# A change to a kernel

A Trainium2 kernel in raw Bass. Each change is traced through the code before it is run; then its result is given, and at the end why.

## The inputs

From the reference program:

~~~python
D_MODEL = 1024
BATCH = 1
SEQ = 256
DEPTH = 2
CHUNK = 64
Q_BLOCK = 128
NORM_EPS = 1e-6
N_MIXERS = 2
N_GDN_LAYERS = (DEPTH + 1) // 2
N_MLA_LAYERS = DEPTH // 2
GDN_K_HEADS = D_MODEL // 128
GDN_V_HEADS = 2 * GDN_K_HEADS
GDN_HEAD_K = 128
GDN_HEAD_V = 128
GDN_CONV = 4
GDN_KEY_DIM = GDN_K_HEADS * GDN_HEAD_K
GDN_VAL_DIM = GDN_V_HEADS * GDN_HEAD_V
GDN_CONV_DIM = 2 * GDN_KEY_DIM + GDN_VAL_DIM
GDN_IN_DIM = GDN_CONV_DIM + GDN_VAL_DIM + 2 * GDN_V_HEADS
MLA_HEADS = D_MODEL // 128
MLA_Q_RANK = 3 * D_MODEL // 8
MLA_KV_RANK = D_MODEL // 4
MLA_NOPE = 128
MLA_ROPE = 64
MLA_V = 128
MLA_IN_DIM = MLA_Q_RANK + MLA_KV_RANK + MLA_ROPE
ROPE_BASE = 10000.0
D_FF = -(-8 * D_MODEL // (3 * 256)) * 256
HEAD_DIM = 64
ROPE_THETA = 10000.0
BLOCK = 128
NEG_INF = -1e30
DA_HEADS = D_MODEL // (2 * HEAD_DIM)
DA_QK = DA_HEADS * 2 * HEAD_DIM
DA_V = DA_HEADS * 2 * HEAD_DIM
WINDOW = 128
SW_HEADS = D_MODEL // HEAD_DIM
SW_KV_HEADS = 4
SW_GROUP = SW_HEADS // SW_KV_HEADS
def setup_inputs(seed=0):
    out = dict(first_inputs(seed))
    for name, value in second_inputs(seed + 1).items():
        if name != "x":
            out[name + "_2"] = value
    return out
def setup_inputs(seed=0):
    import zlib
    import numpy as np
    out = dict(_drawn_inputs(seed))
    spreads = {}
    factors = {'gdn_out_norm': 2.866,
     'mla_q_norm': 8.0,
     'mla_kv_norm': 6.503,
     'ffn_norm_2': 3.323,
     'da_q_norm_2': 5.159,
     'da_k_norm_2': 5.117,
     'da_subln_2': 3.762,
     'kv_norm_2': 8.0,
     'k_norm_2': 8.0,
     'sw_q_norm_2': 8.0,
     'sw_sinks_2': 24.132}
    for name, (base, spread) in spreads.items():
        noise = np.random.default_rng([zlib.crc32(name.encode()), seed]).standard_normal(out[name].shape)
        drawn = base * np.exp(spread * noise) if base else spread * noise
        out[name] = __import__('jax').numpy.asarray(drawn.astype(out[name].dtype))
    for name, factor in factors.items():
        out[name] = (out[name] * factor).astype(out[name].dtype)
    return out
~~~

## The kernel

This version passes the check below. Parts that the changes do not touch are left out, as marked.

~~~python
from contextlib import ExitStack
import math
import concourse.bass as bass
from concourse import mybir
F32 = mybir.dt.float32
F32R = mybir.dt.float32r
I32 = mybir.dt.int32
BF16 = mybir.dt.bfloat16
ALU = mybir.AluOpType
ACT = mybir.ActivationFunctionType
AX_X = mybir.AxisListType.X
P = 128
SEQ = 256
T = SEQ // P
# ... lines 15 to 21 left out
KH, VH, GD = 8, 16, 128
QKV = (2 * KH + VH) * GD
VAL = VH * GD
QKV_TILES = QKV // P
TAPS = 4
GH = 4
GROUPS = VH // GH
GA = GH // 2
GROUP_TILES = 2 * GA + GH
LEVELS = 7
STEPS = (LEVELS - 1) // 2
# ... lines 33 to 52 left out
for _name, _cols in [("gdn_a_log", VH), ("gdn_dt_bias", VH), ("da_lambda_2", 4 * HD), ("da_q_norm_2", 2 * HD), ("da_k_norm_2", 2 * HD),
# ... lines 54 to 60 left out
for _name, _cols in [("ident", P), ("cum", P), ("ones", P), ("incl", P), ("level", LEVELS * P),
# ... lines 62 to 65 left out
class Signals:
    def __init__(self, sem):
        self.x_loaded = [sem(f"x_loaded{t}") for t in range(T)]
        self.gates_loaded = sem("gates_loaded")
        self.angles_loaded = sem("angles_loaded")
        self.levels_loaded = sem("levels_loaded")
        self.late_loaded = sem("late_loaded")
        self.rows_loaded = sem("rows_loaded")
        self.stored = sem("stored")
        self.seeded = sem("seeded")
        self.table_psum = sem("table_psum")
        self.table_ready = sem("table_ready")
        self.angles = sem("angles")
        self.rope_ready = sem("rope_ready")
        self.act_step = sem("act_step")
        self.dve_step = sem("dve_step")
        self.pool_step = sem("pool_step")
        self.w_hi = sem("w_hi")
        self.w_lo = sem("w_lo")
        self.piece_used = sem("piece_used")
        self.hi = sem("hi")
        self.ffn_hi = sem("ffn_hi")
        self.ffn_prod = sem("ffn_prod")
        self.ffn_mm = sem("ffn_mm")
        self.ffn_tp = sem("ffn_tp")
        self.xT_psum = sem("xT_psum")
        self.xg_ready = sem("xg_ready")
        self.h_hi = sem("h_hi")
        self.h_lo = sem("h_lo")
        self.ssq_done = sem("ssq_done")
        self.rs_done = sem("rs_done")
        self.y_ready = sem("y_ready")
        self.out_ready = sem("out_ready")
        self.ba_psum = sem("ba_psum")
        self.qup_psum = sem("qup_psum")
        self.kvup_psum = sem("kvup_psum")
        self.lat_hi = sem("lat_hi")
        self.x_ready = sem("x_ready")
        self.sq_done = sem("sq_done")
        self.inv_done = sem("inv_done")
        self.rstd_done = sem("rstd_done")
        self.hn_v = sem("hn_v")
        self.sums = sem("sums")
        self.half_sum = sem("half_sum")
        self.tp_psum = sem("tp_psum")
        self.tp_v = sem("tp_v")
        self.tp_a = sem("tp_a")
        self.ffn_sg = sem("ffn_sg")
        self.ffn_act = sem("ffn_act")
        self.conv_done = sem("conv_done")
        self.silu_done = sem("silu_done")
# ... lines 117 to 124 stand in the diff
        self.gl_ready = sem("gl_ready")
        self.gcum_psum = sem("gcum_psum")
        self.gcum_ready = sem("gcum_ready")
        self.eg_ready = sem("eg_ready")
        self.kq_psum = sem("kq_psum")
        self.kq_sq = sem("kq_sq")
        self.beta_ready = sem("beta_ready")
        self.scales_ready = sem("scales_ready")
        self.gb_psum = sem("gb_psum")
        self.diff_ready = sem("diff_ready")
        self.dexp_ready = sem("dexp_ready")
        self.d_ready = sem("d_ready")
        self.kk_psum = sem("kk_psum")
        self.qk_psum = sem("qk_psum")
        self.at_ready = sem("at_ready")
        self.qk_ready = sem("qk_ready")
        self.y0_ready = sem("y0_ready")
        self.gx_psum = sem("gx_psum")
        self.gx_ready = sem("gx_ready")
        self.steps_summed = sem("steps_summed")
        self.p_psum = sem("p_psum")
        self.p_ready = sem("p_ready")
        self.q_psum = sem("q_psum")
        self.less_ready = sem("less_ready")
        self.w_psum = sem("w_psum")
        self.w_ready = sem("w_ready")
        self.r_psum = sem("r_psum")
        self.gy_ready = sem("gy_ready")
        self.v_psum = sem("v_psum")
        self.vt_ready = sem("vt_ready")
        self.u_psum = sem("u_psum")
        self.vd_ready = sem("vd_ready")
        self.s_psum = sem("s_psum")
        self.s_ready = sem("s_ready")
        self.ks_psum = sem("ks_psum")
        self.qs_psum = sem("qs_psum")
        self.qs_read = sem("qs_read")
        self.r_ready = sem("r_ready")
        self.vn1_ready = sem("vn1_ready")
        self.o_psum = sem("o_psum")
        self.g_end = sem("g_end")
        self.og_sq = sem("og_sq")
        self.og_ready = sem("og_ready")
        self.og_psum = sem("og_psum")
        self.og_hi = sem("og_hi")
        self.og_lo = sem("og_lo")
        self.kr_copied = sem("kr_copied")
        self.kr_ready = sem("kr_ready")
        self.lss_done = sem("lss_done")
# ... lines 174 to 208 left out
    def __init__(self, sem, name, rounds, scale, masks, dv, by=None):
# ... lines 210 to 219 left out
        self.eng, self.sem, self.n, self.turn = eng, sem, 0, 0
# ... lines 221 to 224 left out
    def wait(self):
        self.eng.wait_ge(self.sem, self.turn + self.n)
    def begin(self, i, per):
        self.start, self.per = self.n, per
# ... lines 229 to 233 left out
def program(nc, a, out):
    with ExitStack() as ctx:
        def sb(name, cols, dt=F32, rows=P):
            return ctx.enter_context(nc.sbuf_tensor(name, [rows, cols], dt))
        def sem(name):
            return ctx.enter_context(nc.semaphore(name))
        s = Signals(sem)
        psum = ctx.enter_context(nc.psum_tensor("psum", [P, 8 * HALF], F32))
        B = [psum[:, i * HALF:(i + 1) * HALF] for i in range(8)]
# ... lines 243 to 274 left out
        def const(name):
            at, cols = CONST[name]
            return consts[:, at:at + cols]
        ident, ones = const("ident"), const("ones")
        LEVEL_AT, MASKS_AT = CONST["level"][0], CONST["mask_mla"][0]
# ... lines 280 to 316 left out
        a_ba = add([piece(a["gdn_w_in"], 0, KC, QKV + VAL, 2 * VH)])
# ... lines 318 to 327 left out
        a_gout = add_projection(a["gdn_w_out"], VH)
# ... lines 329 to 374 left out
            return g_x[:, t, 0:GH // 2, :].rearrange("p q (e n) -> p (q e) n", e=2)
        g_p = take(T, GH, P)
        cv = take(4, SEQ)
        ba_rows = cell(SEQ)
        ba = cell(T * 2 * VH).rearrange("p (t n) -> p t n", t=T)
        beta = cell(T * VH).rearrange("p (t n) -> p t n", t=T)
        gl = cell(T * VH).rearrange("p (t n) -> p t n", t=T)
        gcum = cell(T * VH).rearrange("p (t n) -> p t n", t=T)
        ed0 = cell(VH)
        neg_eg1, eg1 = cell(VH), cell(VH)
        tmp32 = [cell(T * VH).rearrange("p (t n) -> p t n", t=T) for _ in range(3)]
        kq_ssq = [cell(2 * T * GA) for _ in range(2)]
        kq_root = [cell(2 * T * GA) for _ in range(2)]
        k_len, k_inv, q_inv = ([cell(T * GA) for _ in range(2)] for _ in range(3))
        beta_k = [cell(T * GH) for _ in range(2)]
        oss, oss_root = ([cell(T * GH) for _ in range(2)] for _ in range(2))
        l_cat = view(arena, 0, T, LAT)
        l_kr2 = view(arena, 1408, T, 2, ROPE)
        l_krT = view(arena, 1664, SEQ)
        l_qr = view(arena, 1920, T, LH, ROPE)
        l_qnT = view(arena, 2944, LH, SEQ)
        l_knT = view(arena, 4992, LH, SEQ)
        l_v = view(arena, 7040, T, LH, 129)
        l_cqT = view(parts, 9104, 2, QR // P, SEQ)
        l_ckvT = view(parts, 10640, 2, KVR // P, SEQ)
        l_squares = view(work, 2048, T, QR + KVR)
        l_qrT = view(work, 7936, LH // 2, SEQ)
        lss, lat_rs = cell(2 * T), cell(2 * T)
        at_o = view(work, 0, T, D)
        at_oT = view(parts, 0, 2, 8, SEQ)
        at_s = view(work, 5632, 2, 2, 3 * P)
        at_pT = view(work, 7168, 2, 3 * P)
        at_maps = view(work, 4096, T, 2, P)
        nmax, esum, erecs = ([cell(4).rearrange("p (t j) -> p t j", t=T) for _ in range(2)] for _ in range(3))
        esink = [cell(4).rearrange("p (t j) -> p t j", t=T) for _ in range(4)]
        scratch = view(work, 6400, 4096)
        qk_sq = view(work, 6400, 2, T, HALF)
        rot = view(work, 8448, 4, T, HALF // 2)
        d_qk = view(arena, 0, T, 2048)
        d_v = view(arena, 4096, T, DA_HEADS, 129)
        d_qT = view(arena, 6160, 8, SEQ)
        d_kT = view(arena, 8208, 8, SEQ)
        w_k = view(arena, 4096, T, SW_KV, HD)
        w_v = view(arena, 4608, T, SW_KV, HD + 1)
        w_k2 = view(arena, 5128, T, SW_KV, 2, HD)
        w_qT = view(arena, 6152, 8, SEQ)
        w_q = view(arena, 8200, T, D)
        w_kT = view(arena, 10248, SW_KV, SEQ)
        sw_squares = view(work, 2048, 3, T, HALF)
        q_by = cell(T * 16).rearrange("p (t n) -> p t n", t=T)
# ... lines 425 to 430 stand in the diff
        posf = cell(4)
        rotary = view(work, 11264, 3, 2 * T, 32)
        ang, turn_, m1 = rotary[:, 0, :, :], rotary[:, 1, :, :], rotary[:, 2, :, :]
        def masks_of(at, heads):
            return const("level")[:, at * P:(at + 1) * P].unsqueeze(1).to_broadcast([P, heads, P])
        def per_head(vec, n=GD):
            return vec.unsqueeze(2).to_broadcast([P, vec.shape[1], n])
        def by_head(flat):
            return flat.rearrange("p (h n) -> p h n", h=GH)
        def both(v):
            return v.rearrange("p t h n -> p (t h) n")
        def g_step(g, step, t):
            return (g * STEPS + step) * T + t + 1
        def later_blocks(v, step, first):
            n = 2 << (2 * step)
            if len(v.shape) == 2:
                return v.rearrange("p (b m) -> p b m", m=4 * n)[:, :, first * n:4 * n]
            return v.rearrange("p h (b m) -> p h b m", m=4 * n)[:, :, :, first * n:4 * n]
        def packed(flat, step, first):
            n = 2 << (2 * step)
            cols = P * (4 - first) // 4
            return flat[:, 0:GH * cols].rearrange("p (h b m) -> p h b m", h=GH, m=(4 - first) * n)
        def tile_bank(i):
            return B[(6, 7, 5)[i % 3] if i < 7 else 6 + i % 2][:, 0:SEQ]
        def kv_latents():
            return [(l_ckvT[:, :, n, :], 4, n * SEQ, gain("mla_kv_norm", n)) for n in range(KVR // P)]
        def q_latents():
            return [(l_cqT[:, :, n, :], 4 + n // 2, (n % 2) * SEQ, gain("mla_q_norm", n)) for n in range(QR // P)]
        NORM_GAINS = {0: ("norm_mix", 0), 1: ("norm_ffn", 0), 2: ("norm_mix", 8), 3: ("norm_ffn", 8),
                      5: ("attn_norm_2", 0), 6: ("ffn_norm_2", 0), 7: ("attn_norm_2", 8), 8: ("ffn_norm_2", 8)}
        TURN = {k: n for n, k in enumerate(sorted(NORM_GAINS)[1:])}
        GAINED = {k: n for n, k in enumerate(k for k in TURN if k != 7)}
        WEIGHT_GAINS = {n0 + r: [GAIN_AT[name] + row + 2 * (r % 4) + q for q in range(2)]
                        for n0, count, name, row in ((a_kv, 4, "kv_norm_2", 0), (a_swq, 8, "attn_norm_2", 8)) for r in range(count)}
        MAGIC = 1597463007.0
        ROUND = 1.5 * 2.0 ** 23
        TWO_PI = (6.28125, 0.00193500518798828125, 3.0199159819567e-07)
        PI_IN = 3.1415925
        def piece_slot(slots, n):
            k, cols, _ = pieces[n]
            return slots[n % len(slots)][:, 0:k * cols]
        def gain_row(k, h):
            name, row = NORM_GAINS[k]
            at = GAIN_AT[name] + row + 4 * h
            return gains[:, at:at + 4].unsqueeze(2).to_broadcast([P, 4, P])
        def turned_tiles(dst, b, t, h):
            return dst[:, b, 4 * h:4 * h + 4, t * P:(t + 1) * P]
        def quads(flat):
            return flat.rearrange("p (k n) -> p k n", k=4)
        def pairs(flat):
# ... lines 481 to 487 left out
        def split_high(act, n):
# ... lines 489 to 493 left out
            if n in WEIGHT_GAINS:
                for q, row in enumerate(WEIGHT_GAINS[n]):
                    half = slice(q * HALF, (q + 1) * HALF)
# ... lines 497 to 501 left out
        def split_low(dve, n):
# ... lines 503 to 505 left out
            if n in WEIGHT_GAINS:
                for q, row in enumerate(WEIGHT_GAINS[n]):
                    half = slice(q * HALF, (q + 1) * HALF)
# ... lines 509 to 530 left out
        def fill_bank(pe, call, n):
# ... lines 532 to 534 left out
            for src, col in call.fills[n][0]:
                rows, cols = src.shape[0], src.shape[1]
                last = nc.tensor.transpose(bank[0:cols, col:col + rows], src, ident[0:rows, 0:rows])
# ... lines 538 to 575 left out
        def pair_fills(source, dst, tiles, by=None):
# ... lines 577 to 610 left out
        def keys_of(t):
            return slice(t * P, t * P + (t + 1) * P)
# ... lines 613 to 621 left out
        def rotate_gained(own, tt, src, dst, tables, steps=(0, 1, 2), read=None):
# ... lines 623 to 625 left out
            for step in steps[:]:
                if step < 2:
                    for q in (2 * step, 2 * step + 1):
                        own(tt(m[q], (x1, x2, x2, x1)[q], tables[q].unsqueeze(2).to_broadcast([P, src.shape[1], n, 32]), ALU.mult))
# ... lines 630 to 640 left out
        def rotate_maps(own, tt, at, side):
            x1, x2 = (at.rearrange("p t (h m two n) -> p t h m two n", m=2, two=2, n=32)[:, :, :, :, e, :] for e in range(2))
            m = [rot[:, q, :, :].rearrange("p t (h m n) -> p t h m n", m=2, n=32) for q in range(4)]
            for q, xx in enumerate((x1, x2, x2, x1)):
                for t in range(T):
                    table = da_tables[:, side, q, t, :, :].unsqueeze(1).to_broadcast([P, 4, 2, 32])
# ... lines 647 to 659 left out
        def rotate_chunk(own, tt, src, dst, pairs=halves_of, table=1):
            n = src.shape[2]
            c, si = (rope[:, table, f, :, :].unsqueeze(2).to_broadcast([P, T, n, 32]) for f in range(2))
# ... lines 663 to 690 left out
        def _(pe):
            mm = nc.tensor.matmul
            def first_norm():
                for t in range(T):
                    pe.wait_ge(s.hn_v, t + 1)
                    for n, (ins, _) in enumerate(tp_norm0.fills):
                        for src, col in ins[t::T]:
                            last = nc.tensor.transpose(B[n][:, col:col + P], src, ident)
                        if t:
                            last.then_inc(s.tp_psum, 1)
            def turn_x(k, t):
                pe.wait_ge(s.x_ready, 2 * TURN[k] + t + 1)
                for h in range(2):
                    for q in range(4):
                        f = 4 * h + q
                        last = nc.tensor.transpose(B[4 + 2 * t + h][:, q * P:(q + 1) * P], x[:, t, f * P:(f + 1) * P], ident)
# ... lines 707 to 709 left out
            def mm3(out, lhs, rhs, start, stop):
                mm(out, lhs[0], rhs[0], start=start, stop=False)
                mm(out, lhs[0], rhs[1], start=False, stop=False)
                return mm(out, lhs[1], rhs[0], start=False, stop=stop)
# ... lines 714 to 769 left out
                    if n == 0 and second:
                        second()
                    part(n, 1).then_inc(s.piece_used, 1)
                for t in range(T):
                    if k is None and t:
                        last_halves(pr, src)
                        continue
                    for n in range(pr.pieces - TAIL, pr.pieces):
                        if ready and t == 0:
                            ready(n)
                        last = part(n, t)
                        if t:
                            last.then_inc(s.piece_used, 1)
                            if k and n == pr.pieces - TAIL:
                                turn_x(k, 0)
                    if t == 0:
                        last.then_inc(s.sums, 1)
            def tile(i):
                n = tile_piece[i]
                w = [slot[:, :].rearrange("p (k n) -> p k n", k=KC) for slot in (w_high[n % SPLIT], w_low[n % SPLIT])]
                if i >= 3:
                    pe.wait_ge(s.conv_done, i - 2 if i < 8 else i - 1)
                if i % GROUP_TILES < 2 and i >= 2 * GROUP_TILES:
                    pe.wait_ge(s.z_silu, 2 * (i // GROUP_TILES - 2) + i % 2 + 1)
                pe.wait_ge(s.w_lo, n + 1)
                for k in range(KC):
                    last = mm3(tile_bank(i), [w[b][:, k, :] for b in range(2)],
                               [hT[:, b, k, :] for b in range(2)], k == 0, k == KC - 1)
                last.then_inc(s.piece_used, 1)
            def z_quarter(g, r):
                w = landed(pe, z_piece[g] + r)
                for t in range(T):
                    if r == 0:
                        if g + 1 < GROUPS:
                            pe.wait_ge(s.conv_done, GROUP_TILES * (g + 1) + 7 + t)
                        else:
                            pe.wait_ge(s.z_silu, 2 * (g - 1) + t + 1)
                    for j in range(2):
                        last = mm3(B[6 + t][:, :], [hT[:, b, 2 * r + j, t * P:(t + 1) * P] for b in range(2)],
                                   [w[b][:, j, :] for b in range(2)], r + j == 0, 2 * r + j == KC - 1)
                last.then_inc(s.piece_used, 1)
            def beta_and_gate():
                w = landed(pe, a_ba)
                for k in range(KC):
                    if k % 2 == 0:
                        emptied(pe, tp_norm0.base + k // 2)
                    last = mm3(B[4][0:2 * VH, 0:SEQ], [w[b][:, k, :] for b in range(2)],
                               [hT[:, b, k, :] for b in range(2)], k == 0, k == KC - 1)
                last.then_inc(s.piece_used, 1)
            def turned_masks():
# ... lines 820 to 832 stand in the diff
                            last = nc.tensor.transpose(B[(4 if g else 2) + a_][:, (t * GA + q) * P:(t * GA + q + 1) * P],
# ... lines 834 to 846 stand in the diff
                if g:
                    pe.wait_ge(s.kq_sq, g + 1)
                else:
                    pe.wait_ge(s.conv_done, 6)
                for a_, done in ((0, s.kk_psum), (GA, s.qk_psum)):
                    for t in range(T):
                        for q in range(GA):
                            last = mm(B[4 + a_ // GA][:, (t * GA + q) * P:(t * GA + q + 1) * P], qkvT[:, g, q, t * P:(t + 1) * P],
                                      qkvT[:, g, a_ + q, t * P:(t + 1) * P], start=True, stop=True)
                    last.then_inc(done, 1)
            def turned_v(g):
                pe.wait_ge(s.silu_done, 4 * g + 4)
                if g:
                    pe.wait_ge(s.g_end, g)
                else:
                    pe.wait_ge(s.kq_sq, 1)
                for t in range(T):
                    for h in range(GH):
                        last = nc.tensor.transpose(B[2 + t][:, h * P:(h + 1) * P],
                                                   qkvT[:, g, 2 * GA + h, t * P:(t + 1) * P], ident)
                last.then_inc(s.v_psum, 1)
            def turned_y(g, t):
                for h in range(GH):
                    last = nc.tensor.transpose(B[t][:, h * P:(h + 1) * P], g_y[:, t, h, :], ident)
                last.then_inc(s.gx_psum, 1)
            def turned_outputs(g, bank):
                pe.wait_ge(s.og_ready, g + 1)
                if g < GROUPS - 1:
                    pe.wait_ge(s.vt_ready, 4 * g + 8)
                for q in range(GA):
                    for e in range(2):
                        for t in range(T):
                            at = (2 * q + e) * P
                            last = nc.tensor.transpose(B[bank + q][:, e * SEQ + t * P:e * SEQ + (t + 1) * P],
                                                       gd_o[g][:, t, at:at + P], ident)
                    last.then_inc(s.og_psum, 1)
            def heads(bank, lhs, rhs, done):
                for h in range(GH):
                    last = mm(B[bank][:, h * P:(h + 1) * P], lhs(h), rhs(h), start=True, stop=True)
                last.then_inc(done, 1)
            def inverse_step(g, step):
                def each_head(t, rhs, of_bank, ready, done):
                    pe.wait_ge(ready, g_step(g, step, t))
                    for h in range(GH):
                        last = mm(of_bank(B[t])[:, h], g_p[:, t, h, :], rhs(t, h), start=True, stop=True)
                    last.then_inc(done, 1)
                for t in range(T):
                    pe.wait_ge(s.gx_ready, g_step(g, step, t))
                    for h in range(GH):
                        last = mm(B[t][:, h * P:(h + 1) * P], g_at[:, t, h, :], g_x[:, t, h, :], start=True, stop=True)
# ... lines 897 to 943 left out
            def group(g):
# ... lines 945 to 948 left out
                else:
                    pe.wait_ge(s.diff_ready, 1)
                for t in range(T):
                    turned_y(g, t)
                for step in range(STEPS):
                    inverse_step(g, step)
                    if step < STEPS - 1:
# ... lines 956 to 959 left out
                pe.wait_ge(s.gy_ready, g_step(g, STEPS - 1, 1))
# ... lines 961 to 980 left out
            def ffn(F, k, after=None):
# ... lines 982 to 991 left out
                def turn_hidden(c):
                    for t in range(T):
                        pe.wait_ge(s.ffn_prod, at + 2 * c + t + 1)
                        for q in range(2):
                            last = nc.tensor.transpose(bank(c, t)[:, q * P:(q + 1) * P], sg[:, c % 2, t, q * P:(q + 1) * P], ident)
# ... lines 997 to 1024 left out
            def attention(A, q, k, v, outs=None, ready=None, first_in=None, late=((2, 0), (3, 2)), beside=None, again=None, second=None):
                def scores(i):
                    u = i % 2
                    for t in range(T):
                        for n in range(len(q(i, 0, t))):
                            for j in range(2):
                                mm(B[2 * u + j][:, keys_of(t)], q(i, j, t)[n], k(i, j, t)[n], start=(n == 0), stop=False)
                        for j in range(2):
                            tiles_ = [(kt, A.masks[1 if kt == t else 0]) for kt in range(t + 1)]
                            tiles_ = [(kt, shade) for kt, shade in tiles_ if shade is not None]
                            for n, (kt, shade) in enumerate(tiles_):
                                last = mm(B[2 * u + j][:, (t + kt) * P:(t + kt + 1) * P], ident_b, shade, start=False,
                                          stop=(n == len(tiles_) - 1))
                    last.then_inc(A.scores, 1)
                def turned_maps(i):
                    for j in range(2):
                        pe.wait_ge(A.exps, i * 2 + j + 1)
                        for n in range(3):
                            last = nc.tensor.transpose(B[4 + j][:, n * P:(n + 1) * P], at_s[:, i % 2, j, n * P:(n + 1) * P], ident)
                        last.then_inc(A.pT_psum, 1)
                def values(i):
# ... lines 1046 to 1048 left out
                    for j in range(2):
                        pe.wait_ge(A.pT, i * 2 + j + 1)
                        for t in range(T):
                            for kt in range(t + 1):
                                last = mm(B[6 + t][:, j * wide:(j + 1) * wide], at_pT[:, j, (t + kt) * P:(t + kt + 1) * P],
# ... lines 1054 to 1071 left out
                        again()
                        scores(i + 2)
                        continue
                    if i + 2 < A.rounds:
                        scores(i + 2)
                    elif outs and i == A.rounds - 1:
                        turned_out(0)
                        turned_out(1)
                    values(i)
                if not outs:
                    return None
                def outputs_in(n):
                    for m, at in late:
                        if n == at:
                            turned_out(m)
                    if n % 2 == 0:
                        emptied(pe, outs.base + n // 2)
                return outputs_in
            def all_written(A):
                return lambda: pe.wait_ge(A.end, A.rounds)
            def idle_products(n):
                for _ in range(n):
                    mm(B[7][:, 0:P], zeros, zeros, start=True, stop=True)
            pe.wait_ge(s.seeded, 1)
            idle_products(20)
            pe.wait_ge(s.rows_loaded, 16 * 3)
            nc.tensor.transpose(B[4][:, 0:N_GAINS], work[0:N_GAINS, 0:P], ident[0:N_GAINS, 0:N_GAINS]).then_inc(s.table_psum, 1)
            nc.tensor.transpose(B[5][:, 0:P], work[:, P:2 * P], ident).then_inc(s.table_psum, 1)
            first_norm()
            idle_products(4)
            pe.wait_ge(s.table_ready, 2)
            beta_and_gate()
            tile(0)
            pe.wait_ge(s.ba_copied, 1)
            for t in range(T):
                last = nc.tensor.transpose(B[1][:, t * 2 * VH:(t + 1) * 2 * VH], ba_rows[0:2 * VH, t * P:(t + 1) * P],
                                           ident[0:2 * VH, 0:2 * VH])
            last.then_inc(s.ba_psum, 1)
            tile(1)
            tile(2)
            pe.wait_ge(s.gates_loaded, 32)
            pe.wait_ge(s.gl_ready, 1)
            mm(B[4][:, 0:T * VH], const("cum"), gl.rearrange("p t n -> p (t n)"), start=True, stop=True)
            mm(B[4][:, T * VH:T * VH + VH], ones, gl[:, 0, :], start=True, stop=True).then_inc(s.gcum_psum, 1)
            gate_rows(0)
            tile(3)
            turned_masks()
            tile(4)
            tile(5)
            turned_kq(0)
# ... lines 1122 to 1127 stand in the diff
                group(g)
            def outputs_in(n):
                if n == 9:
                    turned_outputs(GROUPS - 1, 0)
                if n == 12:
                    pe.wait_ge(s.og_lo, 2 * GROUPS)
            projection(a_gout, outputs, 1, outputs_in, done=4)
            ffn(ffns[0], 1, 2)
            def turned_latents(to, first, tiles, done):
                pe.wait_ge(s.latn_ready, done)
                for t in range(T):
                    for n in range(tiles):
                        last = nc.tensor.transpose(B[4 + n // 2][:, (n % 2) * SEQ + t * P:(n % 2) * SEQ + (t + 1) * P],
                                                   l_cat[:, t, first + n * P:first + (n + 1) * P], ident)
                    if to:
                        last = nc.tensor.transpose(B[5][:, t * P:(t + 1) * P], l_kr2[:, t, :, :].rearrange("p a n -> p (a n)"), ident)
                last.then_inc(s.latT_psum, 1)
            def keys_in(r):
                if r == 3:
                    pe.wait_ge(s.kr_ready, 1)
                    turned_latents(True, QR, KVR // P, 1)
            def keys_up(c):
                w = [[v_[:, 0, :].rearrange("p (h m n) -> p h m n", h=4, m=2) for v_ in landed(pe, a_kvup + 2 * c + k)] for k in range(2)]
                for n in range(2):
                    if c and n == 0:
                        pe.wait_ge(s.latn_ready, 2)
                    for q in range(2):
                        for k in range(2):
                            last = mm3(B[[6, 7, 2, 3][2 * c + n]][:, q * SEQ:(q + 1) * SEQ], [w[k][b][:, 2 * n + q, 0, :] for b in range(2)],
                                       [l_ckvT[:, b, k, :] for b in range(2)], k == 0, k == 1)
                    last.then_inc(s.kvup_psum, 1)
                return w
            def values_up(c, w):
                for t in range(T):
                    if c:
                        pe.wait_ge(s.kn_ready, t + 1)
                    for k in range(2):
                        last = mm3(B[6 * c + t][:, :], [l_ckvT[:, b, k, t * P:(t + 1) * P] for b in range(2)],
                                   [w[k][b][:, :, 1, :] for b in range(2)], k == 0, k == 1)
                        if t == T - 1:
                            last.then_inc(s.piece_used, 1)
            def queries_up(c):
                w = [[v_[:, 0, :].rearrange("p (h n) -> p h n", h=4) for v_ in landed(pe, a_qup + 3 * c + k)] for k in range(3)]
                for t in range(T):
                    pe.wait_ge(s.v_ready, 2 * c + t + 1)
                    for k in range(3):
                        last = mm3(B[6 * c + t][:, 0:SEQ], [l_cqT[:, b, k, t * P:(t + 1) * P] for b in range(2)],
                                   [w[k][b][:, :, NOPE:NOPE + ROPE] for b in range(2)], k == 0, k == 2)
                last.then_inc(s.qup_psum, 1)
# ... lines 1177 to 1275 left out
        def _(act):
# ... lines 1277 to 1373 left out
            act.dma_start(const("inv_freq"), a["consts"][:, N_CONST - 32:N_CONST]).then_inc(s.angles_loaded, 16)
# ... lines 1375 to 1401 left out
            def squares_kq(g):
                act.wait_ge(s.kq_psum, g + 1)
                if g:
                    act.wait_ge(s.r_psum, g_step(g - 1, STEPS - 1, 1))
# ... lines 1406 to 1410 left out
            def gate_diff(g):
                act.wait_ge(s.gb_psum, g + 1)
                for t in range(T):
                    for h in range(GH):
                        n = g * GH + h
                        last = f(g_d[:, t, h, :], B[(4 if g else 0) + t][:, h * P:(h + 1) * P], ACT.Relu, scale=-1.0,
                                 bias=gcum[:, t, n:n + 1])
                last.then_inc(s.diff_ready, 1)
            def gate_exp(g):
                act.wait_ge(s.diff_ready, g + 1)
# ... lines 1421 to 1460 left out
            f(tmp32[2], ba[:, :, 0:VH], ACT.Exp, scale=-1.0)
# ... lines 1462 to 1464 left out
            act.dma_start(const("level"), a["consts"][:, LEVEL_AT:MASKS_AT]).then_inc(s.levels_loaded, 16)
# ... lines 1466 to 1471 left out
            f(eg1, gcum[:, 1, :], ACT.Exp).then_inc(s.eg_ready, 1)
# ... lines 1473 to 1527 left out
            for g in range(GROUPS):
# ... lines 1529 to 1531 left out
                for step in range(STEPS):
                    copy_w(g, step)
                    beside_level(g, 2 * step + 1)
                    if step < STEPS - 1:
# ... lines 1536 to 1694 left out
        def _(dve):
# ... lines 1696 to 1814 left out
            def attention(A, write, sink=False, turned=None, beside=None, between=None, ended=None):
                outs, sums = outputs_of(A)
                def maxima(i):
# ... lines 1818 to 1825 left out
                    each = sinks[:, 2 * i:2 * i + 2].unsqueeze(1).to_broadcast([P, T, 2])
# ... lines 1827 to 1859 left out
            def per_map(e, dv):
                return e.unsqueeze(3).to_broadcast([P, T, 2, dv])
# ... lines 1862 to 1867 left out
            def scaled(c, src, n, before):
                dve.wait_ge(s.hss_ready, before + c + 1)
                return tt(groups(src), groups(src), chunk_stat(c, n).unsqueeze(3).to_broadcast([P, T, n, HD]), ALU.mult)
            def rotate(x1, x2, o1, o2, table, t, n):
                c = rope[:, table, 0, t, :].unsqueeze(1).to_broadcast([P, n, 32])
                si = rope[:, table, 1, t, :].unsqueeze(1).to_broadcast([P, n, 32])
# ... lines 1874 to 1900 left out
            v.tensor_copy(ba_rows[0:2 * VH, :], B[4][0:2 * VH, 0:SEQ]).then_inc(s.ba_copied, 1)
# ... lines 1902 to 1918 left out
            def key_scales(g):
# ... lines 1920 to 1926 left out
                for t in range(T):
                    last = tt(beta_k[u][:, t * GH:(t + 1) * GH].rearrange("p (q e) -> p q e", q=GA),
                              beta[:, t, g * GH:(g + 1) * GH].rearrange("p (q e) -> p q e", q=GA),
                              k_inv[u][:, t * GA:(t + 1) * GA].unsqueeze(2).to_broadcast([P, GA, 2]), ALU.mult)
# ... lines 1931 to 1943 left out
            def gate_causal(g):
                dve.wait_ge(s.dexp_ready, g + 1)
                tt(both(g_d), both(g_d), const("incl").unsqueeze(1).to_broadcast([P, T * GH, P]), ALU.mult).then_inc(s.d_ready, 1)
# ... lines 1947 to 1959 left out
            def first_y(g):
                own.wait()
                tt(both(g_y), ident.unsqueeze(1).to_broadcast([P, T * GH, P]), both(g_p), ALU.subtract).then_inc(s.y0_ready, 1)
            def query_products(g):
                dve.wait_ge(s.qk_psum, g + 1)
                dve.wait_ge(s.d_ready, g + 1)
                for t in range(T):
                    for q in range(GA):
                        n = t * GA + q
                        last = tt(g_qk[:, t, 2 * q:2 * q + 2, :], B[5][:, n * P:(n + 1) * P].unsqueeze(1).to_broadcast([P, 2, P]),
# ... lines 1970 to 1973 left out
                dve.wait_ge(s.og_sq, g + 1)
                own(ts(sums, sums, 1.0 / GD, EPS, ALU.mult, ALU.add))
                own.wait()
                own(root_of(oss_root[g % 2], sums))
            def gated(g):
                dve.wait_ge(s.z_silu, 2 * g + 2)
                own.wait()
                for t in range(T):
                    for h in range(GH):
                        at = gd_o[g][:, t, h * GD:(h + 1) * GD]
                        n = t * GH + h
                        last = stt(at, at, oss_root[g % 2][:, n:n + 1], gd_z[g][:, t, h * GD:(h + 1) * GD], ALU.mult, ALU.mult)
                last.then_inc(s.og_ready, 1)
            def outputs_low(g, bank):
                for q in range(GA):
                    dve.wait_ge(s.og_hi, GA * g + q + 1)
                    hi, lo = (gd_oT[:, g, b, 2 * q:2 * q + 2, :] for b in range(2))
                    stt(lo, pairs(B[bank + q][:, :]), gain("gdn_out_norm", 0), hi.bitcast(F32), ALU.mult, ALU.subtract).then_inc(s.og_lo, 1)
            dve.wait_ge(s.gates_loaded, 32)
            for n in range(2):
                own(tt(lam_row[:, 128 * n:128 * n + 64], lam_row[:, 128 * n:128 * n + 64], lam_row[:, 128 * n + 64:128 * n + 128], ALU.mult))
            own.wait()
            for n in range(2):
                last = v.reduce_sum(lam[:, n:n + 1], lam_row[:, 128 * n:128 * n + 64], AX_X)
            last.then_inc(s.lam_sums, 1)
            split_low(dve, a_ba + SPLIT)
            dve.wait_ge(s.ba_psum, 1)
            own(v.tensor_copy(ba.rearrange("p t n -> p (t n)"), B[1][:, 0:T * 2 * VH]))
            own.wait()
            own(tt(tmp32[0], ba[:, :, VH:2 * VH], dtb.unsqueeze(1).to_broadcast([P, T, VH]), ALU.add))
            own.wait()
            stt(tmp32[1], tmp32[0], -1.0, tmp32[0], ALU.mult, ALU.max).then_inc(s.ba_abs, 1)
            conv(0)
            dve.wait_ge(s.lam_ready, 1)
            own(tt(lam[:, 2:3], lam[:, 1:2], lam[:, 0:1], ALU.subtract))
            own.wait()
            own(ts(lam[:, 3:4], lam[:, 2:3], -LAMBDA_INIT, None, ALU.add))
            own.wait()
            dve.wait_ge(s.ba_act, 1)
            own(stt(tmp32[0], tmp32[0], 0.0, tmp32[1], ALU.max, ALU.add))
            own(ts(beta, tmp32[2], 1.0, None, ALU.add))
            own.wait()
            own(v.reciprocal(beta, beta))
            stt(gl, tmp32[0], -1.0, alog.unsqueeze(1).to_broadcast([P, T, VH]), ALU.mult, ALU.mult).then_inc(s.gl_ready, 1)
            split_low(dve, tile_piece[0] + SPLIT)
            tiles(1)
            dve.wait_ge(s.gcum_psum, 1)
            own(v.tensor_copy(gcum.rearrange("p t n -> p (t n)"), B[4][:, 0:T * VH]))
            own.wait()
# ... lines 2023 to 2030 stand in the diff
            tiles(4)
            tiles(5)
            key_scales(0)
# ... lines 2034 to 2039 stand in the diff
            other_scales(0)
            def beside_level(g, lv):
                more = g + 1 < GROUPS
                at = GROUP_TILES * (g + 1)
                if lv == 1:
                    if g:
                        split_low(dve, z_piece[g - 1] + 2 + SPLIT)
                        split_low(dve, z_piece[g - 1] + 3 + SPLIT)
                    query_products(g)
                    if g and more:
                        tiles(at)
                elif lv == 2:
                    if more:
                        if g == 0:
                            tiles(at)
                        tiles(at + 1)
                    if g:
                        output_roots(g - 1)
                    if more:
                        tiles(at + 2)
                elif lv == 3:
                    if more:
                        tiles(at + 3)
                    if g:
                        gated(g - 1)
                    if more:
                        tiles(at + 4)
                elif lv == 4 and more:
                    tiles(at + 5)
                elif lv == 5:
                    if more:
                        tiles(at + 6)
                    if g:
                        outputs_low(g - 1, 2)
                    if more:
                        gate_causal(g + 1)
                elif lv == 6 and more:
                    tiles(at + 7)
                if not more and 3 <= lv:
                    split_low(dve, z_piece[g] + lv - 3 + SPLIT)
            for g in range(GROUPS):
                for step in range(STEPS):
                    for t in range(T):
                        dve.wait_ge(s.p_psum, g_step(g, step, t))
                        tt(g_p[:, t, :, :], by_head(B[t][:, :]), masks_of(1 + step, GH), ALU.mult).then_inc(s.p_ready, 1)
                    for t in range(T):
                        dve.wait_ge(s.q_psum, g_step(g, step, t))
                        yt = later_blocks(g_y[:, t, :, :], step, 1)
                        tt(yt, yt, packed(B[t], step, 1), ALU.subtract).then_inc(s.less_ready, 1)
# ... lines 2089 to 2218 left out
            def output_norm(b):
# ... lines 2220 to 2225 left out
                by = y.rearrange("p (t h) -> p t h", t=T).unsqueeze(3).to_broadcast([P, T, 4, 128])
# ... lines 2227 to 2245 left out
            def keys_roped():
                by = chunk_stat(1, SW_KV).unsqueeze(3).to_broadcast([P, T, SW_KV, HD])
# ... lines 2248 to 2303 left out
        def _(pool):
# ... lines 2305 to 2310 left out
            for n in range(4):
                own(ts(ang[:, n, :], const("inv_freq"), posf[:, n:n + 1], None, ALU.mult))
# ... lines 2313 to 2333 left out
            doubled = const("level")[:, P:LEVELS * P].rearrange("p (step two n) -> p step two n", two=2, n=P)
# ... lines 2335 to 2337 left out
            copy(ident_b, ident)
            copy(shade_mla, const("mask_mla")[:, 0:P])
            copy(shade_causal, const("mask_da")[:, 0:P])
            copy(shade_window, const("mask_sw")[:, P:2 * P]).then_inc(s.shades_ready, 1)
            pool.wait_ge(s.shades_ready, 1)
            pool.wait_ge(s.rope_ready, 1)
            for side, name in enumerate(("da_q_norm_2", "da_k_norm_2")):
                g1, g2 = (vector(name).rearrange("p (m two n) -> p m two n", m=2, two=2)[:, :, e, :].unsqueeze(1).to_broadcast([P, T, 2, 32])
                          for e in range(2))
                for q, (by, angle) in enumerate(((g1, 0), (g2, 1), (g2, 0), (g1, 1))):
                    last = tt(da_tables[:, side, q, :, :, :], rope[:, 1, angle, :, :].unsqueeze(2).to_broadcast([P, T, 2, 32]), by, ALU.mult)
            last.then_inc(s.tables_made, 1)
            def roped(chunks, gains_, before):
                for c, gain_ in enumerate(gains_):
# ... lines 2352 to 2354 left out
                    own(tt(at, at, gain_.unsqueeze(1).unsqueeze(1).to_broadcast([P, T, HALF // wide, wide]), ALU.mult))
# ... lines 2356 to 2359 left out
            for side, name in enumerate(("k_norm_2", "sw_q_norm_2")):
                g1, g2 = (vector(name)[:, 32 * e:32 * e + 32].unsqueeze(1).to_broadcast([P, T, 32]) for e in range(2))
# ... lines 2362 to 2367 left out
def constants():
# ... lines 2369 to 2372 left out
        at, cols = CONST[name]
        out[:, at:at + cols] = value
    put("ident", np.eye(P))
    put("cum", r[:, None] <= r[None, :])
    put("incl", r[:, None] <= r[None, :])
    put("ones", 1.0)
    put("level", np.concatenate([((r[None, :] >> n) % 2 == 1) & ((r[:, None] >> n) == (r[None, :] >> n) - 1)
# ... lines 2380 to 2411 left out
~~~

## The check

Each version is built for the chip and then run in the instruction-level simulator with its race detector on. The run must end, and the outputs must be finite and agree with the reference within bounds. A version can fail by a data race, a semaphore race, a deadlock, NaN or inf, wrong values, a read of memory that it has not written, or a refusal by the build. The simulator fills memory that was never written with NaN and refuses most reads of bytes that still belong to an earlier tile. The race detector takes semaphore waits and drains, with what follows from them, as order. Queue order serves between TensorE's matmuls and transposes, except in the row-tile case below; on another engine it does not order a compute instruction's write after an earlier compute instruction's read, whatever the distance. It also counts as data races, when nothing orders them, two engines on one PSUM bank and 32-partition quadrant, reads included; two matmuls from different row tiles of one tiling mode into one bank and quadrant; and two Pool instructions in which different Q7 cores both read or both write the same 16 partitions, the cores being counted from each operand's start partition. A wait on an engine's compute instruction covers its earlier compute instructions. Most reads of SBUF or PSUM bytes last written under another tensor's name are refused, padding included.

## Change 1, to the kernel above

~~~diff
--- before.py
+++ after.py
@@ -117,8 +117,8 @@
         self.tap_done = sem("tap_done")
         self.z_silu = sem("z_silu")
         self.shades_ready = sem("shades_ready")
-        self.mask_psum = sem("mask_psum")
-        self.mask_ready = sem("mask_ready")
+        self.turned_psum = sem("turned_psum")
+        self.turned_ready = sem("turned_ready")
         self.ba_copied = sem("ba_copied")
         self.ba_abs = sem("ba_abs")
         self.ba_act = sem("ba_act")
@@ -425,6 +425,7 @@
         hss = cell(64)
         out_rs = cell(2 * 4 * T).rearrange("p (b n) -> p b n", b=2)
         lam = cell(4)
+        gate_columns, gate_lines = (const("level")[:, n * P:(n + 1) * P] for n in (4, 6))
         warm = cell(8)
         seed = cell(32)
         zeros = view(work, 4096, P)
@@ -820,13 +821,13 @@
                 pe.wait_ge(s.steps_summed, 1)
                 for step in range(STEPS):
                     last = nc.tensor.transpose(B[2][:, step * P:(step + 1) * P], const("level")[:, (2 * step + 1) * P:(2 * step + 2) * P], ident)
-                last.then_inc(s.mask_psum, 1)
+                last.then_inc(s.turned_psum, 1)
             def turned_kq(g):
                 pe.wait_ge(s.silu_done, 4 * g + 2)
                 if g:
                     pe.wait_ge(s.diff_ready, g + 1)
                 else:
-                    pe.wait_ge(s.mask_ready, 1)
+                    pe.wait_ge(s.turned_ready, 1)
                 for a_ in range(2):
                     for t in range(T):
                         for q in range(GA):
@@ -834,13 +835,20 @@
                                                        qkvT[:, g, a_ * GA + q, t * P:(t + 1) * P], ident)
                 last.then_inc(s.kq_psum, 1)
             def gate_rows(g):
-                pe.wait_ge(s.gl_ready, 1)
                 if g:
                     pe.wait_ge(s.qk_ready, g)
-                for t in range(T):
-                    for h in range(GH):
-                        last = mm(B[(4 if g else 0) + t][:, h * P:(h + 1) * P],
-                                  gl[:, t, g * GH + h:g * GH + h + 1].to_broadcast([P, P]), const("cum"), start=True, stop=True)
+                    pe.wait_ge(s.turned_ready, 3)
+                else:
+                    pe.wait_ge(s.gl_ready, 1)
+                for h in range(GH):
+                    for t in range(T):
+                        if g:
+                            rows = slice(64 * t, 64 * t + 64)
+                            at = 64 * t + t * VH + g * GH + h
+                            last = mm(B[4 + t][:, h * P:(h + 1) * P], ident[rows, at:at + 1].to_broadcast([64, P]), gate_lines[rows, :],
+                                      start=True, stop=True)
+                        else:
+                            last = mm(B[t][:, h * P:(h + 1) * P], gl[:, t, h:h + 1].to_broadcast([P, P]), const("cum"), start=True, stop=True)
                 last.then_inc(s.gb_psum, 1)
             def products(g):
                 pe.wait_ge(s.silu_done, 4 * g + 2)
@@ -1122,6 +1130,9 @@
             tile(6)
             pe.wait_ge(s.gcum_ready, 1)
             products(0)
+            pe.wait_ge(s.turned_ready, 2)
+            pe.wait_ge(s.diff_ready, 1)
+            nc.tensor.transpose(B[1][:, 0:P], gate_columns, ident).then_inc(s.turned_psum, 1)
             for i in range(7, 10):
                 tile(i)
             for g in range(GROUPS):
@@ -2023,8 +2034,13 @@
             tt(ed0, B[4][:, T * VH:T * VH + VH], gcum[:, 0, :], ALU.subtract).then_inc(s.gcum_ready, 1)
             tiles(2)
             tiles(3)
-            dve.wait_ge(s.mask_psum, 1)
-            v.tensor_copy(const("level")[:, P:(1 + STEPS) * P], B[2][:, 0:STEPS * P]).then_inc(s.mask_ready, 1)
+            dve.wait_ge(s.turned_psum, 1)
+            v.tensor_copy(const("level")[:, P:(1 + STEPS) * P], B[2][:, 0:STEPS * P]).then_inc(s.turned_ready, 1)
+            own(v.memset(gate_columns, 0.0))
+            own.wait()
+            for at in (0, 64):
+                last = v.tensor_copy(gate_columns[:, at:at + T * VH], gcum.rearrange("p t n -> p (t n)"))
+            last.then_inc(s.turned_ready, 1)
             gate_causal(0)
             dve.wait_ge(s.eg_ready, 1)
             own(ts(neg_eg1, eg1, -1.0, None, ALU.mult))
@@ -2034,6 +2050,8 @@
             tiles(6)
             key_products(0)
             conv(7)
+            dve.wait_ge(s.turned_psum, 2)
+            v.tensor_copy(gate_lines, B[1][:, 0:P]).then_inc(s.turned_ready, 1)
             first_level(0)
             first_y(0)
             split_low(dve, tile_piece[7] + SPLIT)
~~~

### Trace

1. Hunks in order.
 - Semaphores `mask_psum`/`mask_ready` become `turned_psum`/`turned_ready`.
 - `gate_columns`, `gate_lines` are new names for level blocks 4 and 6 (128 columns each) of `consts`.
 - `turned_masks` and `turned_kq(0)` use the new semaphore names.
 - `gate_rows(g)`, g>0: drops the `gl_ready` wait, adds `turned_ready >= 3`, uses 64-row matmuls into B[4], B[5], h outside t. g=0 still writes B[0], B[1] from `gl` and `cum`.
 - PE after `products(0)`: waits `turned_ready >= 2` and `diff_ready >= 1`, transposes `gate_columns` into B[1], increments `turned_psum`.
 - DVE after the mask copy: memset of `gate_columns`, `own.wait()`, two copies of `gcum`, increment of `turned_ready`.
 - DVE after `conv(7)`: waits `turned_psum >= 2`, copies B[1] to `gate_lines`, increments `turned_ready`.

2. Are blocks 4 and 6 free? LEVELS = 7, so blocks are 0..6. Pool's `doubled` covers blocks 1..6 as pairs (1,2), (3,4), (5,6). PE waits `steps_summed >= 1`, transposes blocks 1, 3, 5, and DVE copies the result to blocks 1, 2, 3. The loop reads `masks_of(1 + step, GH)`, step 0..2, hence blocks 1..3. The printed lines show no later reader of 4 or 6. The load and Pool's use reach DVE through `steps_summed`, PE, then `turned_psum >= 1`. The memset on block 4 and the copy to block 6 are therefore ordered after them. The same tensor `consts` owns the bytes, so no foreign name arises.

3. Same-engine order on DVE. The Trainium skill (VectorE page, on DRAIN) says that a same-engine read after write is not safe without a semaphore. Here `own(v.memset(gate_columns, 0.0))` is followed by `own.wait()`, then copies go to columns 0..31 and 64..95, which are disjoint. Their source `gcum` was written by `own(v.tensor_copy(gcum...))` with `own.wait()` before `ed0`. The second copy's increment covers the first. The other columns keep zero, so the transpose reads no NaN.

4. Values. The transpose gives B[1][c, p] = gate_columns[p, c]. Row t*16+n holds gcum[p, t, n] and row 64+t*16+n holds it again. For g=1, h=0: t=0 has at = 0+0+4 = 4, rows 0..63; t=1 has at = 64+16+4 = 84, rows 64..127, and row 84 is flat column 20 = t 1, n 4. For g=3, h=3: at = 15 and 95. All lie inside the filled rows. `ident[rows, at:at+1]` broadcast has a one only in partition `at`, so each output row is gcum[p, t, n]. The old form summed gl[k,t,n]*cum[k,p], with cum one for k<=p. `gcum` came from `mm(B[4]..., const("cum"), gl)`, which is the same sum. The zeros elsewhere multiply finite numbers. The values agree.

5. Operand legality. Both operands of each new matmul start at partition 0 or 64, with K=64 and M=N=128; output is 128 fp32 columns inside one bank. `ident` and `gate_lines` are both in `consts`, a dtype that the old matmul already paired with `gl`. Memset and copies are VectorE on SBUF or one PSUM input. Nothing is illegal.

6. Do row tiles collide? The Trainium skill (PSUM page) says that two TensorE writes from different row tiles of one tiling mode into one bank and quadrant raise a collision. The banks differ for every h. Each matmul has start=True and its own columns, so no accumulation depends on the cleared bits. The increment sits on h=3, t=1; the skill's TensorE page says that matmuls end in program order, so it covers B[4] as well.

7. Older content of B[4], B[5]. `products(g-1)` wrote kk to B[4] and qk to B[5]; the kept `qk_ready >= g` covers the DVE's reads, which waited on those writes. After the new matmuls, ACT reads both banks and `turned_kq(g)` waits `diff_ready >= g+1`. Full-array writes are thus separated from row-tile ones by semaphores.

8. B[1] before the new transpose: `gate_rows(0)` wrote it and ACT's `gate_diff(0)` reads it. PE waits `diff_ready >= 1`, incremented on the last read. B[1]'s older reader, the `ba` copy on DVE, precedes `gl_ready`. Bank clear.

9. B[1] after it. Could `turned_y(0, 1)` overwrite B[1] while DVE is copying it? Tiles 7, 8, 9 use banks 7, 6, 7. `turned_v` uses 2 and 3. `turned_y` reads `g_y`, made by `first_y(0)`, which stands after the `gate_lines` copy on DVE and increments `y0_ready`. The wait itself is in left-out lines at the top of `group`, but reading `g_y` needs it already; it covers the earlier DVE copy. `diff_ready >= 1` alone would not suffice. On the printed evidence this closes.

10. Deadlock. `turned_ready` reaches 2 before `gate_causal(0)`, needing only `turned_psum` 1 and `gcum`. PE's `products(0)` already waits `conv_done >= 6`, which lies beyond `gate_causal(0)` and its `dexp_ready`, so `diff_ready` 1 has come. DVE's `conv(7)` needs PE's tile(7), which follows the transpose; tile(7) needs `conv_done >= 5`, tile(8) needs 7, and tile(9) needs 8, given by `conv(7)`. DVE then finds `turned_psum` = 2. `turned_ready` = 3 follows before any group's `gate_rows`. No cycle.

11. Semaphore races. `turned_psum` is incremented by PE only (1, 2) and the second increment follows `turned_ready >= 2`, hence DVE's first wait. `turned_ready` is incremented by DVE only, to 1, 2, 3, in order. Each wait has one meeting increment.

12. Removed wait: `gl_ready` for g>0 guarded `gl`, no longer read there. `gate_lines` is guarded by 3; `ident` was used by PE long before.

13. Weighing: no fault stands. The riskiest new access is B[1] between the transpose, the DVE copy and `turned_y(0, 1)`; `first_y`'s `y0_ready`, after the copy on DVE, closes it. The forecast is a pass.

Verdict before the run: it passes the check (chance of passing: 86 in 100).

### Result

The version passed the check. It also gave the right result on a Trainium2 chip.

## Why change 1 passed

A near version failed with a data race:

~~~text
PsumBankConflict: PSUM bank conflict (core 0): PE WRITE(psum) and the earlier PE WRITE(psum) both use PSUM bank 4, partitions 0-31, and nothing orders them: the earlier instruction is PE instruction #395 and engine PE is only synchronized with PE instructions through #386. PSUM collision: two Tensor Engine matmuls from different row tiles (stationary operands at SBUF partitions 0 and 64, tiling mode 64x128) write the same PSUM bank quadrant (partitions 0-127 and 0-127) without ordering. The PE array runs different row tiles of one tiling mode concurrently; on trn2 this is NRT error 1004 (PSUM_COLLISION) at 4 or more fp32 columns per matmul and silently wrong sums at 1-2 columns.
[cut]
~~~

From that version to this one:

~~~diff
--- before.py
+++ after.py
@@ -841,9 +841,9 @@
                 else:
                     pe.wait_ge(s.gl_ready, 1)
-                for t in range(T):
-                    for h in range(GH):
+                for h in range(GH):
+                    for t in range(T):
                         if g:
-                            rows = slice(64 * (h % 2), 64 * (h % 2) + 64)
-                            at = 64 * (h % 2) + t * VH + g * GH + h
+                            rows = slice(64 * t, 64 * t + 64)
+                            at = 64 * t + t * VH + g * GH + h
                             last = mm(B[4 + t][:, h * P:(h + 1) * P], ident[rows, at:at + 1].to_broadcast([64, P]), gate_lines[rows, :],
                                       start=True, stop=True)
~~~

The easiest place to break was `gate_rows(g)` for g>0. Each matmul now contracts only 64 rows, so its operands start at partition 0 or 64 and it runs in one of two row tiles. The PSUM page of the Trainium skill and the message both state the rule: writes from different row tiles of one tiling mode to one bank and quadrant collide unless they are ordered. PE queue order does not supply that order.

Here `rows = slice(64 * t, 64 * t + 64)` ties the row tile to t, and the output is `B[4 + t]`. The tile at partition 0 writes only bank 4 and the tile at 64 writes only bank 5, for all four h.

The near version used `slice(64 * (h % 2), ...)`. Within t=0, h=0 wrote bank 4 from rows 0..63 and h=1 wrote bank 4 from rows 64..127 with no wait between. The message names exactly this: bank 4, operands at partitions 0 and 64, mode 64x128. The h and t it met are likely 0 and 1 at t=0.

The values also hold. `gate_columns` repeats the 32 `gcum` columns at 0 and 64, so `at` from 4 to 15 (t=0) and 84 to 95 (t=1) selects filled rows. `turned_ready >= 3` orders the reads of `gate_lines`. The other new risk, `B[1]`, is guarded by `diff_ready >= 1` before the transpose.

The trace in hindsight. The forecast was right. Step 6 decided it: it asked the row-tile question and closed it with one bank per row tile. Step 9 rests on a wait for `y0_ready` in left-out lines at the top of `group`. Step 2's claim that blocks 4 and 6 have no later reader goes only as far as the printed lines, and step 7 relies on left-out DVE code for the readers of banks 4 and 5. The simulator pass settles these for the checker: no race, no wrong mask and no deadlock. The chip run gave the right result, which supports the values there.

To carry over. When full-height matmuls are cut to 64 rows, list the row tile and the PSUM bank of every iteration: one bank and quadrant must not receive writes from two row tiles of one tiling mode without a wait or an explicit drain between them, since PE queue order does not count there.
